# A change to a kernel

A Trainium2 kernel in raw Bass. Each change is traced through the code before it is run; then its result is given, and at the end why.

## The inputs

From the reference program:

~~~python
D_MODEL = 1024
BATCH = 1
SEQ = 4096
DEPTH = 1
DEC_BATCH = 1
DEC_SEQ = 64
PAST_LEN = 4096
CHUNK = 64
RET_HEADS = 4
RET_DK = D_MODEL // 8
RET_DV = D_MODEL // 8
RET_WIDTH = RET_HEADS * RET_DV
ATT_HEAD_DIM = 64
ATT_Q_HEADS = (D_MODEL // 2) // ATT_HEAD_DIM
ATT_KV_HEADS = 2
ATT_GROUP = ATT_Q_HEADS // ATT_KV_HEADS
ATT_WIDTH = ATT_Q_HEADS * ATT_HEAD_DIM
WINDOW = 128
MIX_WIDTH = RET_WIDTH + ATT_WIDTH
IN_WIDTH = (2 * RET_HEADS * RET_DK + RET_HEADS * RET_DV + RET_WIDTH
            + ATT_WIDTH + 2 * ATT_KV_HEADS * ATT_HEAD_DIM + ATT_WIDTH)
ROPE_BASE = 10000.0
NORM_EPS = 1e-6
GN_EPS = 1e-5
kernel_name = "hymba_retention_swa_sink_stream_step"
_drawn_inputs = setup_inputs
def setup_inputs(seed: int = 0) -> dict:
    key = jax.random.key(seed)
    ks = jax.random.split(key, 16)
    f = jnp.float32
    D = D_MODEL
    x_prompt = jax.random.normal(ks[0], (BATCH, SEQ, D), f)
    x_sample = jax.random.normal(ks[1], (DEC_BATCH, DEC_SEQ, D), f)
    c_prompt = jax.random.normal(ks[2], (BATCH, D), f)
    c_sample = jax.random.normal(ks[3], (DEC_BATCH, D), f)
    state_ret = 0.5 * jax.random.normal(ks[4], (DEPTH, DEC_BATCH, RET_HEADS, RET_DK, RET_DV), f)
    cache_k = jax.random.normal(ks[5], (DEPTH, DEC_BATCH, WINDOW, ATT_KV_HEADS, ATT_HEAD_DIM), f)
    cache_v = jax.random.normal(ks[6], (DEPTH, DEC_BATCH, WINDOW, ATT_KV_HEADS, ATT_HEAD_DIM), f)
    norm_g = 1.0 + 0.02 * jax.random.normal(ks[7], (DEPTH, D), f)
    w_ada = 0.5 * jax.random.normal(ks[8], (DEPTH, D, 3 * D), f) * D ** -0.5
    b_ada = 0.01 * jax.random.normal(ks[9], (DEPTH, 3 * D), f)
    w_in = jax.random.normal(ks[10], (DEPTH, D, IN_WIDTH), f) * D ** -0.5
    sink = 0.5 * jax.random.normal(ks[11], (DEPTH, ATT_Q_HEADS), f)
    w_out = jax.random.normal(ks[12], (DEPTH, MIX_WIDTH, D), f) * MIX_WIDTH ** -0.5
    final_g = 1.0 + 0.02 * jax.random.normal(ks[13], (D,), f)
    return {"x_prompt": x_prompt, "x_sample": x_sample, "c_prompt": c_prompt, "c_sample": c_sample,
            "state_ret": state_ret, "cache_k": cache_k, "cache_v": cache_v,
            "norm_g": norm_g, "w_ada": w_ada, "b_ada": b_ada, "w_in": w_in, "sink": sink,
            "w_out": w_out, "final_g": final_g}
def setup_inputs(seed=0):
    import zlib
    import numpy as np
    out = dict(_drawn_inputs(seed))
    spreads = {}
    factors = {'sink': 38.765, 'final_g': 7.524}
    for name, (base, spread) in spreads.items():
        noise = np.random.default_rng([zlib.crc32(name.encode()), seed]).standard_normal(out[name].shape)
        drawn = base * np.exp(spread * noise) if base else spread * noise
        out[name] = __import__('jax').numpy.asarray(drawn.astype(out[name].dtype))
    for name, factor in factors.items():
        out[name] = (out[name] * factor).astype(out[name].dtype)
    return out
~~~

## The kernel

This version passes the check below. Parts that the changes do not touch are left out, as marked.

~~~python
import itertools
from contextlib import ExitStack
import concourse.bass as bass
from concourse import mybir
F32 = mybir.dt.float32
F32R = mybir.dt.float32r
ALU = mybir.AluOpType
ACT = mybir.ActivationFunctionType
P = 128
D = 1024
KC = D // P
SEQ = 4096
NT = SEQ // P
SAMPLE = NT
# ... lines 15 to 28 left out
def build_program(nc, x_prompt, x_sample, c_prompt, c_sample, state_ret, cache_k, cache_v, norm_g, w_ada,
# ... lines 30 to 34 left out
    with ctx:
        def sb(name, shape, dt=F32, where=ctx):
            return where.enter_context(nc.sbuf_tensor(name, shape, dt))
        def sem(name):
            return ctx.enter_context(nc.semaphore(name))
        wh = sb("wh", [P, 4, KC, COLS], F32R)
        wl = sb("wl", [P, 4, KC, COLS], F32R)
        hf = sb("hf", [P, KC, P])
        hh0 = sb("hh0", [P, KC, P], F32R)
        hl0 = sb("hl0", [P, KC, P], F32R)
# ... lines 45 to 61 left out
        stage4 = sb("stage4", [P, 2048], F32, opening)
        opening.close()
        hh1 = sb("hh1", [P, KC, P], F32R, phase_a)
        hl1 = sb("hl1", [P, KC, P], F32R, phase_a)
# ... lines 66 to 93 left out
        c_wide = k_t[:, 0:KC * 32].rearrange("p (k c) -> p k c", k=KC)
        bias_rows = sb("bias_rows", [P, COLS], F32, phase_a)
        phase_a.close()
        wkvh = sb("wkvh", [P, KC, KV], F32R)
        wkvl = sb("wkvl", [P, KC, KV], F32R)
# ... lines 99 to 114 left out
        yh = sb("yh", [P, KC, P], F32R)
        yl = sb("yl", [P, KC, P], F32R)
# ... lines 117 to 130 left out
        sinks = tiny_b[:, 72:80]
        xts = [xt0, xt1]
        hf_flat = hf[:, 0:4, :].rearrange("p k r -> p (k r)")
        hhs, hls = [hh0, hh1], [hl0, hl1]
        stages = [stage01[:, 0], stage01[:, 1], stage23[:, 0], stage23[:, 1], stage4[:, :]]
        bank = [ctx.enter_context(nc.psum_tensor(f"bank{i}", [P, COLS], F32)) for i in range(8)]
        za0, za1, xb0, xb1, qs_b, ky_b, out_b, upd_b = bank
        swap = xb1
        x_banks = (xb0, xb1), (out_b, upd_b)
        qv_b, kg_b, out0_b, out1_b = bank[0:4]
# ... lines 141 to 147 stand in the diff
        w_hi_done, w_lo_done, gate_rows, gate_stored, b_rows_loaded = (
            sem(n) for n in ("w_hi_done", "w_lo_done", "gate_rows", "gate_stored", "b_rows_loaded"))
        x_loaded, rope_loaded, h_stored, yr_stored = (sem(n) for n in ("x_loaded", "rope_loaded", "h_stored", "yr_stored"))
        ssq_done, rstd_mean, rstd_done, xn_done, x_transposed, h_done, hi_done, lo_done = (
            sem(n) for n in ("ssq_done", "rstd_mean", "rstd_done", "xn_done", "x_transposed", "h_done", "hi_done", "lo_done"))
        za_ready = sem("za_ready")
        zq_read, q_done, qt_done, zk_read, k_done, k_transposed, kt_done = (
            sem(n) for n in ("zq_read", "q_done", "qt_done", "zk_read", "k_done", "k_transposed", "kt_done"))
        q_mul, k_mul = sem("q_mul"), sem("k_mul")
        vdec_done, v_done, rg_tanh, rg_done, s_ready, st_done, out_ready, upd_ready, state_done = (
            sem(n) for n in ("vdec_done", "v_done", "rg_tanh", "rg_done", "s_ready", "st_done", "out_ready",
                             "upd_ready", "state_done"))
        gn_stat_done, gn_mv_done, gn_var_done, gn_rstd_done, gn_done, yr_done = (
            sem(n) for n in ("gn_stat_done", "gn_mv_done", "gn_var_done", "gn_rstd_done", "gn_done", "yr_done"))
        state_out, wide_set = sem("state_out"), sem("wide_set")
        rows_cleared, h_front, hi_front, lo_front = sem("rows_cleared"), sem("h_front"), sem("hi_front"), sem("lo_front")
        fixed_loaded, out_tab_loaded, last_yr_loaded, hb_loaded, yr_loaded, cache_loaded, newer_loaded, older_v_loaded, kv_out = (
            sem(n) for n in ("fixed_loaded", "out_tab_loaded", "last_yr_loaded", "hb_loaded", "yr_loaded", "cache_loaded", "newer_loaded",
                             "older_v_loaded", "kv_out"))
        xb_loaded = [sem(f"xb{u}_loaded") for u in range(2)]
        y_stored = [sem(f"y{u}_stored") for u in range(2)]
        b_set, b_split, bh_hi, zb_ready = (sem(n) for n in ("b_set", "b_split", "bh_hi", "zb_ready"))
        kv_done, aq_done, qk_turned, qk_hi, qk_lo, v_shifted, old_turned = (
            sem(n) for n in ("kv_done", "aq_done", "qk_turned", "qk_hi", "qk_lo", "v_shifted", "old_turned"))
        aqk_stored, aqk_loaded, g_stored, g_loaded = (
            sem(n) for n in ("aqk_stored", "aqk_loaded", "g_stored", "g_loaded"))
        p_stored = [sem(f"p{half}_stored") for half in range(2)]
        p_loaded = [sem(f"p{half}_loaded") for half in range(2)]
        sb_ready, max_done, bias_done, sarg_done, exp_done, pt_done, pv_ready = (
            sem(n) for n in ("sb_ready", "max_done", "bias_done", "sarg_done", "exp_done", "pt_done", "pv_ready"))
        ag_tanh, ag_done, den_done, rden_done, gate_scaled, gate_turned, ya_done, ya_hi, ya_lo = (
            sem(n) for n in ("ag_tanh", "ag_done", "den_done", "rden_done", "gate_scaled", "gate_turned", "ya_done",
                             "ya_hi", "ya_lo"))
        yr_turned, first_masked = sem("yr_turned"), sem("first_masked")
        q_stored, q_loaded, q_turned = sem("q_stored"), sem("q_loaded"), sem("q_turned")
        k_stored, k_loaded = sem("k_stored"), sem("k_loaded")
        xn_stored, xp_loaded, x_turned = sem("xn_stored"), sem("xp_loaded"), sem("x_turned")
        yr_hi, yr_split, o0_ready, o1_ready, o0_read, o1_read, x0_added, x1_added = (
            sem(n) for n in ("yr_hi", "yr_split", "o0_ready", "o1_ready", "o0_read", "o1_read", "x0_added", "x1_added"))
        fsq0_done, fsq_done, fsum_done, fmean_done, frstd_done, fin_done = (
            sem(n) for n in ("fsq0_done", "fsq_done", "fsum_done", "fmean_done", "frstd_done", "fin_done"))
        block = ctx.enter_context(nc.Block())
        def wait(eng, s, value):
            if not (isinstance(value, int) and value <= 0):
                eng.wait_ge(s, value)
        def phase_a_over(eng):
            eng.wait_ge(yr_done, SAMPLE + 1)
            eng.wait_ge(yr_stored, 16 * (SAMPLE + 1))
            eng.wait_ge(state_out, 32)
# ... lines 197 to 201 left out
        w_ada_k = w_ada.rearrange("(p k) n -> p k n", k=KC)
        pieces = [("ada", w_ada_k[:, k, 0:2 * D]) for k in range(KC)]
# ... lines 204 to 214 left out
        for n in range(len(pieces)):
            s = n % 4 if n < N_EARLY else n % 2
            if KC + 4 <= n < KC + 8:
                s = (4, 0, 1, 2)[n - KC - 4]
            slot_of.append(s)
            turns[s] += len(pieces[n][1]) if isinstance(pieces[n][1], list) else 1
            turn_of.append(turns[s])
        split_pieces = [n for n, p in enumerate(pieces) if p[0] in ("w", "kv")]
        split_no = {n: i for i, n in enumerate(split_pieces)}
        ada_no = {n: i for i, n in enumerate(n for n, p in enumerate(pieces) if p[0] in ("ada", "gate"))}
        def stage_view(n):
            ap = stages[slot_of[n]]
            if pieces[n][0] == "ada":
                return ap
            width = {"w": COLS, "gate": D, "kv": KV}[pieces[n][0]]
            return ap.rearrange("p (k n) -> p k n", n=width)
# ... lines 231 to 237 stand in the diff
            before = [m for m in range(n) if slot_of[m] == slot_of[n]]
            if before:
                wait_piece_used(eng, before[-1])
            if isinstance(pieces[n][1], list):
                for g, src in enumerate(pieces[n][1]):
                    eng.dma_start(stage_view(n)[g * HD:(g + 1) * HD], src).then_inc(stage_loaded[slot_of[n]], 16)
            else:
                eng.dma_start(stage_view(n), pieces[n][1]).then_inc(stage_loaded[slot_of[n]], 16)
        def arrived(eng, n):
            eng.wait_ge(stage_loaded[slot_of[n]], 16 * turn_of[n])
        def part_of(n, low):
            if pieces[n][0] == "kv":
                return (wkvl if low else wkvh)[:, :, :]
            g, k = pieces[n][2:]
            return (wl if low else wh)[:, g, k:k + 4, :]
        def free_of_phase_a(eng, n):
            if n > N_EARLY:
                eng.wait_ge(za_ready, 4 * SAMPLE + pieces[n][2] + 1)
        def split_hi(act, n):
            arrived(act, n)
            free_of_phase_a(act, n)
# ... lines 259 to 271 stand in the diff
            for t in range(2 * lead):
                slot(t // 2, t % 2)
            with eng.Fori(lead, NT // 2 - 1) as i:
                slot(i, 0)
                slot(i, 1)
            for t in range(NT - 2, last + 1):
                slot(t // 2, t % 2)
        def key_rows(rows):
            return aqk_row[rows, :, P:P + 32]
        def by_blocks(ap):
            return ap.rearrange("p (j e c) -> p e j c", j=4, e=2)
        def blocked(ap):
            return ap.rearrange("p (e j c) -> p e j c", e=2, j=4)
        def h_of(i, t):
            return (yh, yl) if static(i) and t == 1 else (hh0, hl0)
        def y_of(i, t):
            return (hh0, hl0) if static(i) and t == SAMPLE else (yh, yl)
# ... lines 289 to 306 left out
        def static(i):
            return isinstance(i, int)
# ... lines 309 to 311 left out
        def _(sp):
            for c, src in enumerate((c_prompt, c_sample)):
                sp.dma_start(c_in[:, c, :], src.rearrange("b (p k) -> (b p) k", k=KC)).then_inc(c_loaded, 16)
# ... lines 315 to 325 left out
            for n in range(4, FIRST_W + 2):
# ... lines 327 to 329 left out
            for n in range(FIRST_W + 2, FIRST_W + 4):
                load_piece(sp, n)
            sp.wait_ge(h_done, 1)
            sp.wait_ge(h_front, 1)
            sp.dma_start(h_dram[0], hf[:, :, :].rearrange("p k r -> p (k r)")).then_inc(h_stored, 16)
# ... lines 335 to 337 left out
            for n in range(FIRST_W + 4, FIRST_GATE):
                load_piece(sp, n)
            sp.dma_start(decay[:, :], decay_tab).then_inc(decay_loaded, 16)
# ... lines 341 to 345 left out
            def slot(i, u):
                t = 2 * i + u
                if static(i) and t == SAMPLE:
# ... lines 349 to 352 left out
                    sp.dma_start(hf[:, :, :].rearrange("p k r -> p (k r)"), h_dram[0]).then_inc(hb_loaded, 16)
# ... lines 354 to 373 left out
                if not static(i) or t + 1 <= SAMPLE:
                    wait(sp, h_done, t + 2)
                    sp.dma_start(h_dram[t + 1], hf[:, :, :].rearrange("p k r -> p (k r)")).then_inc(h_stored, 16)
                    wait(sp, zk_read, t + 1)
                    sp.dma_start(rope[:, :], rope_tab[t + 1]).then_inc(rope_loaded, 16)
                if static(i) and t == SAMPLE + 1:
                    sp.wait_ge(b_split, 1)
                    sp.dma_start(hf[:, :, :].rearrange("p k r -> p (k r)"), h_dram[1]).then_inc(hb_loaded, 16)
# ... lines 382 to 390 left out
                if static(i) and t < 4:
                    load_piece(sp, FIRST_GATE + t)
# ... lines 393 to 419 left out
            def aqk_out(i, u):
                t = 2 * i + u
                wait(sp, kv_done, t + 1)
# ... lines 423 to 426 left out
                if static(i) and t in (NT - 1, SAMPLE):
                    k_new, v_new = (k_prompt, v_prompt) if t == NT - 1 else (k_sample, v_sample)
                    sp.dma_start(k_new.rearrange("p (b c) -> p b c", b=4), key_rows(slice(0, P))).then_inc(kv_out, 16)
# ... lines 430 to 450 left out
            def slot_b(i, u):
# ... lines 452 to 456 left out
                if not static(i) or 1 <= t < SAMPLE:
                    wait(sp, b_split, t + 1)
                    sp.dma_start(hf[:, :, :].rearrange("p k r -> p (k r)"), h_dram[t + 1]).then_inc(hb_loaded, 16)
                if static(i) and t == SAMPLE:
                    sp.wait_ge(qk_turned, t)
                    sp.dma_start(key_rows(slice(0, HALF)), cache_k[HALF:P, :].rearrange("p (b c) -> p b c", b=4)
# ... lines 463 to 522 left out
        def _(pool):
            nc.gpsimd.memset(c_wide[:, :, :], 0.0).then_inc(wide_set, 1)
            nc.gpsimd.memset(bias_rows[:, :], 0.0).then_inc(rows_cleared, 1)
            nc.gpsimd.memset(neg_half, -0.5)
            nc.gpsimd.memset(norm_eps, NORM_EPS)
            nc.gpsimd.memset(gn_eps, GN_EPS)
            nc.gpsimd.memset(zero, 0.0).then_inc(const_set, 1)
            nc.gpsimd.memset(state[:, :], 0.0).then_inc(const_set, 1)
            def prep(i, u):
                t = 2 * i + u
                wait(pool, ssq_done, t + 1)
                nc.gpsimd.tensor_tensor(meansq, ssq[:, 0:1], norm_eps, ALU.add).then_inc(rstd_mean, 1)
                wait(pool, rstd_mean, t + 1)
                wait(pool, xn_done, t)
# ... lines 537 to 543 stand in the diff
                    wait(pool, gn_done, t - 1)
                    nc.gpsimd.tensor_tensor(gn_var, gn_mv[:, :, 1], gn_eps, ALU.add).then_inc(gn_var_done, 1)
                    wait(pool, gn_var_done, t)
                    nc.gpsimd.tensor_tensor(gn_rstd, gn_var, neg_half[:, 0:4], ALU.pow).then_inc(gn_rstd_done, 1)
                if static(i) and t == NT - 2:
                    pool.wait_ge(xn_done, NT)
# ... lines 550 to 560 stand in the diff
                nc.gpsimd.tensor_tensor(ak[:, 0, :], zero.to_broadcast([P, P]), zero.to_broadcast([P, P]), ALU.add)
            nc.gpsimd.memset(v_prev[:, :], 0.0).then_inc(b_set, 1)
            def slot_b(i, u):
                t = 2 * i + u
                if not static(i) or t >= 3:
                    wait(pool, fsq_done, t - 2)
                    wait(pool, fin_done, t - 3)
                    nc.gpsimd.tensor_tensor(meansq, ssq[:, 0:1], ssq[:, 1:2], ALU.add).then_inc(fsum_done, 1)
                    wait(pool, fsum_done, t - 2)
                    nc.gpsimd.tensor_tensor(meansq, meansq, norm_eps, ALU.add).then_inc(fmean_done, 1)
# ... lines 571 to 581 left out
        def _(act):
# ... lines 583 to 591 left out
            def modulate(i, u, sample=False, chunks=range(KC)):
# ... lines 593 to 600 left out
                if sample:
                    nc.scalar.activation(hf[:, :, 0:HALF], heads(xn[:, :], KC)[:, :, 0:HALF], ACT.Copy)
                for k in chunks:
# ... lines 604 to 608 left out
                    last = nc.scalar.activation(hf[:, k, lo:P], src, ACT.Identity, bias=h_shift[:, k, c:c + 1],
                                                scale=h_scale[:, k, c:c + 1])
                last.then_inc(h_done, 1)
            def split_hb(i, u):
# ... lines 613 to 620 left out
                nc.scalar.activation(h_of(i, t)[0][:, :, :], hf[:, :, :], ACT.Copy).then_inc(bh_hi, 1)
            def slot(i, u):
                t = 2 * i + u
                front = not static(i) or t <= SAMPLE
                back = not static(i) or t >= 1
                nxt = (i + (u + 1) // 2, (u + 1) % 2)
                if not static(i) or t + 1 <= SAMPLE:
                    if not (static(i) and t == 0):
                        square(*nxt)
                    if static(i) and t == 0:
# ... lines 631 to 636 stand in the diff
                    for n in range(B_Q, B_OUT):
                        split_hi(act, n)
                if front:
                    wait(act, vdec_done, t + 1)
                    wait(act, out_ready, t)
                    nc.scalar.activation(v_row[:, :], za0[:, :], ACT.Copy).then_inc(v_done, 1)
                if static(i) and t == SAMPLE + 1:
                    split_hb(0, 0)
                    for n in range(B_OUT, B_OUT_LATE):
                        split_hi(act, n)
                if front:
                    if pe_turns(i, t):
                        wait(act, k_transposed, 2 if t else 1)
                        wait(act, s_ready, t)
                        nc.scalar.activation(k_t[:, :], ky_b[:, :], ACT.Copy).then_inc(kt_done, 1)
                    wait(act, za_ready, 4 * t + 4)
                    wait(act, yr_done, t)
                    nc.scalar.activation(r_gate[:, :], za1[:, :], ACT.Tanh, scale=0.5).then_inc(rg_tanh, 1)
            square(0, 0)
# ... lines 656 to 661 stand in the diff
                split_hi(act, n)
            phase_tiles(act, slot, SAMPLE + 1, lead=3)
            act.wait_ge(out_ready, SAMPLE + 1)
            act.wait_ge(k_done, SAMPLE + 1)
            def softmax(i, u, half):
                t = 2 * i + u
                n = 2 * t + half + 1
                wait(act, bias_done, n)
                wait(act, pt_done, n - 2)
                p_out = p_in[:, half].rearrange("p b (g k c) -> p b g k c", g=2, k=3)
# ... lines 672 to 685 left out
            def kv_rows_out(i, u):
# ... lines 687 to 691 left out
                rows = slice(HALF if static(i) and t == SAMPLE else 0, P)
                nc.scalar.activation(key_rows(rows), kg_b[rows, 0:P].rearrange("p (b c) -> p b c", b=4), ACT.Copy)
                nc.scalar.activation(v_of(i, u)[rows, :], kg_b[rows, P:2 * P], ACT.Copy).then_inc(kv_done, 1)
            def aq_rows_out(i, u):
                t = 2 * i + u
                wait(act, zb_ready, 3 * t + 2)
                for g in range(2):
                    last = nc.scalar.activation(aqk_row[:, 2 * g:2 * g + 2, 0:P].rearrange("p e (j c) -> p e j c", j=4),
                                                by_blocks(qv_b[:, g * KV:(g + 1) * KV]), ACT.Copy)
                last.then_inc(aq_done, 1)
            def gate_tanh(i, u):
# ... lines 703 to 705 left out
                for g in range(2):
                    cols = slice(g * KV, (g + 1) * KV)
                    last = nc.scalar.activation(blocked(a_gates[u][:, cols]), by_blocks(ag_bank(i, t)[:, cols]), ACT.Tanh, scale=0.5)
                last.then_inc(ag_tanh, 1)
            def gated_hi(i, t):
# ... lines 711 to 714 left out
                nc.scalar.activation(y_of(i, t - 2)[0][:, 4:8, :].rearrange("p j (i r) -> p j i r", i=4),
                                     g_t[:, :, :, :].rearrange("p i j r -> p j i r"), ACT.Copy).then_inc(ya_hi, 1)
            def queries_hi(i, u):
# ... lines 718 to 720 left out
                for half in range(2):
                    nc.scalar.activation(pair_of(aq_h, half), queries_f(half), ACT.Copy)
                if static(i) and t == SAMPLE:
                    act.wait_ge(old_turned, 1)
                    nc.scalar.activation(ak_h[:, 0, :], old_keys_t, ACT.Copy)
                nc.scalar.activation(key_slots(ak_h, u).rearrange("p s (i r) -> p s i r", i=4),
                                     aqk_f[:, :, 4, :].unsqueeze(1).to_broadcast([P, 1 + u, 4, 32]),
                                     ACT.Copy).then_inc(qk_hi, 1)
# ... lines 729 to 744 left out
            def slot_b(i, u):
# ... lines 746 to 748 left out
                back = not static(i) or 2 <= t <= SAMPLE + 2
# ... lines 750 to 766 left out
                elif not static(i) or t >= 3:
                    squares_of_row()
                if back:
# ... lines 770 to 772 left out
                elif mid:
# ... lines 774 to 792 left out
        def _(dve):
# ... lines 794 to 801 left out
            V.tensor_scalar(c_silu, c_silu, 0.5, None, ALU.mult).then_inc(c_ready, 1)
            def normalise(i, u):
                t = 2 * i + u
                wait(dve, rstd_done, t + 1)
                V.tensor_scalar(xn[:, :], xt0[:, :], rstd, None, ALU.mult).then_inc(xn_done, 1)
            def turn_x(i, u):
                t = 2 * i + u
                wait(dve, xp_loaded, 4 * 16 * (t - 1))
                V.transpose(xn[:, :], xp[:, :]).then_inc(x_turned, 1)
            def split_h(i, u):
# ... lines 812 to 818 stand in the diff
                t = 2 * i + u
                wait(dve, bh_hi, t + 1)
                V.tensor_tensor(h_of(i, t)[1][:, :, :], hf[:, :, :], h_of(i, t)[0][:, :, :].bitcast(F32),
                                ALU.subtract).then_inc(b_split, 1)
            def decayed_values(t):
                wait(dve, za_ready, 4 * t + 3)
                V.tensor_tensor(heads(v_dec[:, :]), heads(za0[:, :]), vdec.unsqueeze(2).to_broadcast([P, RH, DK]),
                                ALU.mult).then_inc(vdec_done, 1)
            def rotate(t, z, row, zread, mul, done):
                z4 = z[:, :].rearrange("p (h e d) -> p h e d", h=RH, e=2)
# ... lines 829 to 836 left out
            def slot(i, u):
                t = 2 * i + u
                front = not static(i) or t <= SAMPLE
                back = not static(i) or t >= 1
                nxt = (i + (u + 1) // 2, (u + 1) % 2)
                more = not static(i) or t + 1 <= SAMPLE
# ... lines 843 to 846 left out
                if more and not (static(i) and t == 0):
                    normalise(*nxt)
                if back:
                    wait(dve, s_ready, t)
                    wait(dve, out_ready, t - 1)
                    if static(i) and t == 1:
                        dve.wait_ge(decay_loaded, 16)
# ... lines 854 to 865 left out
                if static(i) and t == 0:
                    for n in range(FIRST_W + 4, FIRST_W + 6):
                        split_lo(dve, n)
                if back:
# ... lines 870 to 878 left out
                    for h in range(RH):
                        cols = slice(h * DK, (h + 1) * DK)
# ... lines 881 to 885 left out
                if more and not (static(i) and t == 0):
                    turn_x(*nxt)
                if back:
                    wait(dve, gn_rstd_done, t)
                    wait(dve, yr_stored, 16 * (t - 1))
                    for h in range(RH):
                        cols = slice(h * DK, (h + 1) * DK)
                        last = V.tensor_scalar(r_out[:, cols], out_b[:, cols], gn_mv[:, h, 0:1], gn_rstd[:, h:h + 1],
                                               ALU.subtract, ALU.mult)
                    last.then_inc(gn_done, 1)
                    wait(dve, gn_done, t)
                    wait(dve, rg_done, t)
                    V.scalar_tensor_tensor(r_out[:, :], r_out[:, :], 0.5, r_gate[:, :], ALU.mult, ALU.mult).then_inc(yr_done, 1)
                if front:
                    wait(dve, za_ready, 4 * t + 2)
                    wait(dve, upd_ready, t)
                    wait(dve, q_done, t + 1)
                    rotate(t, za1, k_row, zk_read, k_mul, k_done)
                    if static(i) and t == 0:
                        split_lo(dve, FIRST_W + 6)
                        dve.wait_ge(tab_loaded, 32)
# ... lines 907 to 912 stand in the diff
                    else:
                        wait(dve, q_loaded, 4 * 16 * t)
                        V.transpose(q_t[:, :], q_row[:, :]).then_inc(q_turned, 1)
                        wait(dve, q_turned, t + 1)
# ... lines 917 to 923 stand in the diff
                    for h in range(RH):
                        V.tensor_scalar(state_s[:, h * DK:(h + 1) * DK], state_s[:, h * DK:(h + 1) * DK],
                                        GAMMA[h] ** -HALF, None, ALU.mult)
                if front:
                    if not (static(i) and t == 0):
                        decayed_values(t)
                    if static(i) and t == SAMPLE:
                        for n in range(B_GATE, B_OUT):
                            split_lo(dve, n)
                    wait(dve, rg_tanh, t + 1)
# ... lines 934 to 937 left out
                if static(i) and t == 4:
                    dve.wait_ge(ada_used, KC + 4)
                    dve.wait_ge(b_rows_loaded, 64)
                    for j in range(4):
                        rows = slice(32 * j, 32 * j + 2)
# ... lines 943 to 945 left out
            dve.wait_ge(ada_used, KC)
# ... lines 947 to 960 left out
            last.then_inc(mod_ready, 1)
            dve.wait_ge(mod_ready, 1)
            dve.wait_ge(x_transposed, 1)
            for k in range(KC // 2):
                last = V.tensor_scalar(hf[:, k, :], xb0[:, k * P:(k + 1) * P], h_scale[:, k, 0:1],
                                       h_shift[:, k, 0:1], ALU.mult, ALU.add)
            last.then_inc(h_front, 1)
            front = slice(0, KC // 2)
            dve.wait_ge(h_front, 1)
            V.tensor_copy(hh0[:, front, :], hf[:, front, :]).then_inc(hi_front, 1)
# ... lines 971 to 978 stand in the diff
                split_lo(dve, n)
            normalise(0, 1)
            for n in range(FIRST_W + 2, FIRST_W + 4):
                split_lo(dve, n)
            phase_tiles(dve, slot, SAMPLE + 1, lead=3)
            dve.wait_ge(out_ready, SAMPLE + 1)
            def row_max(i, u, half):
                t = 2 * i + u
                n = 2 * t + half + 1
                wait(dve, sb_ready, n)
                wait(dve, sarg_done, n - 1)
                for g in range(2):
                    if static(i) and t == 0:
                        for outside in (slice(0, P), slice(3 * HALF, 4 * HALF)):
                            V.tensor_scalar(s_banks[2 * half + g][:, outside], s_banks[2 * half + g][:, outside], 0.0, MASKED,
                                            ALU.mult, ALU.add).then_inc(first_masked, 1)
                        dve.wait_ge(first_masked, 4 * half + 2 * g + 2)
                    m = 4 * half + 2 * g
                    last = V.tensor_reduce(s_max[:, m:m + 2], s_banks[2 * half + g][:, 0:6 * HALF].rearrange("p (c k) -> p c k", c=2),
                                           mybir.AxisListType.X, ALU.max)
                last.then_inc(max_done, 1)
                hs = slice(4 * half, 4 * half + 4)
                wait(dve, max_done, n)
                wait(dve, exp_done, n - 2)
                V.scalar_tensor_tensor(s_bias[:, hs], s_max[:, hs], -SCORE_SCALE, neg_sink[:, hs], ALU.mult,
                                       ALU.min).then_inc(bias_done, 1)
                wait(dve, bias_done, n)
                V.tensor_tensor(sink_arg[:, hs], s_bias[:, hs], neg_sink[:, hs], ALU.subtract).then_inc(sarg_done, 1)
# ... lines 1007 to 1012 left out
            def split_yr(i, u):
# ... lines 1014 to 1021 left out
                turned = hf[:, 4:8, :] if static(i) and t == NT - 1 else yr_f
                V.transpose(turned[:, :, :].rearrange("p k r -> p (k r)"),
                            hf_flat if last_one else yr_in[:, :]).then_inc(yr_turned, 1)
                if static(i) and t == NT - 1:
                    row_max(i + 1, 0, 0)
                    row_max(i + 1, 0, 1)
# ... lines 1028 to 1035 left out
                V.tensor_tensor(y_lo[:, 0:4, :], turned[:, :, :], y_hi[:, 0:4, :].bitcast(F32), ALU.subtract).then_inc(yr_split, 1)
# ... lines 1037 to 1044 left out
            def gated_lo(i, t):
# ... lines 1046 to 1048 left out
                V.tensor_tensor(y_lo[:, 4:8, :].rearrange("p j (i r) -> p j i r", i=4), ya,
                                y_hi[:, 4:8, :].rearrange("p j (i r) -> p j i r", i=4).bitcast(F32),
                                ALU.subtract).then_inc(ya_lo, 1)
# ... lines 1052 to 1081 left out
            def queries_lo(i, u):
                t = 2 * i + u
                wait(dve, qk_hi, t + 1)
                for half in range(2):
                    V.tensor_tensor(pair_of(aq_l, half), queries_f(half), pair_of(aq_h, half).bitcast(F32), ALU.subtract)
                if static(i) and t == SAMPLE:
                    dve.wait_ge(old_turned, 1)
                    V.tensor_tensor(ak_l[:, 0, :], old_keys_t, ak_h[:, 0, :].bitcast(F32), ALU.subtract)
                V.tensor_tensor(key_slots(ak_l, u).rearrange("p s (i r) -> p s i r", i=4),
                                aqk_f[:, :, 4, :].unsqueeze(1).to_broadcast([P, 1 + u, 4, 32]),
                                key_slots(ak_h, u).rearrange("p s (i r) -> p s i r", i=4).bitcast(F32),
                                ALU.subtract).then_inc(qk_lo, 1)
# ... lines 1094 to 1116 left out
            def first_tiles():
# ... lines 1118 to 1122 left out
                last.then_inc(const_set, 1)
                dve.wait_ge(const_set, 3)
                split_hb(1, 0)
                gate_of(0, 1)
                row_max(0, 0, 0)
                row_max(0, 0, 1)
                split_yr(0, 0)
                turn_queries(1)
                scale_gate(1, 1)
                queries_lo(0, 1)
# ... lines 1133 to 1140 stand in the diff
                scale_gate(2, 0)
                gate_of(1, 0)
                split_hb(1, 1)
                queries_lo(1, 0)
                dve.wait_ge(out_tab_loaded, 32)
                first_out(1, 0)
                second_out(1, 0)
                turn_p(0, 1, 0)
                turn_p(0, 1, 1)
                turn_gate(2, 0)
            def slot_b(i, u):
# ... lines 1152 to 1154 left out
                back = not static(i) or 2 <= t <= SAMPLE + 2
# ... lines 1156 to 1161 left out
                if back:
                    gated(i, t)
                if mid and not (static(i) and t == SAMPLE + 1):
                    row_max(*prev, 0)
                    row_max(*prev, 1)
                if back:
# ... lines 1168 to 1173 left out
                if back and not (static(i) and t - 2 >= NT - 1):
# ... lines 1175 to 1196 left out
                if back:
# ... lines 1198 to 1209 left out
        def _(pe):
            mm = nc.tensor.matmul
            def dense(out, xh, xl, weights, part=(0, 1, 2), chunks=range(KC), first=True, last=True):
# ... lines 1213 to 1222 left out
            def transpose_x(t):
                pe.wait_ge(xn_done, t + 1)
                for k in range(KC):
# ... lines 1226 to 1230 left out
            for k in range(KC):
# ... lines 1232 to 1234 left out
                for j in range(4):
                    last = mm(out_b[32 * j:32 * j + 32, :], c_wide[:, k, :], stages[slot_of[k]][:, j * COLS:(j + 1) * COLS],
                              start=k == 0, stop=k == KC - 1, tile_position=(0, 32 * j))
# ... lines 1238 to 1242 left out
            def dense_first(out, g):
                if g == 0:
                    pe.wait_ge(w_hi_done, 1)
                    pe.wait_ge(hi_front, 1)
                    dense(out, hh0, hl0, group(0), part=(0,), chunks=range(4), last=False)
                    pe.wait_ge(lo_front, 1)
                    dense(out, hh0, hl0, group(0), part=(2,), chunks=range(4), first=False, last=False)
                    pe.wait_ge(w_hi_done, 2)
                    pe.wait_ge(hi_done, 1)
                    dense(out, hh0, hl0, group(0), part=(0,), chunks=range(4, 8), first=False, last=False)
# ... lines 1253 to 1266 stand in the diff
                wait(pe, b_split, t + 1)
# ... lines 1268 to 1275 stand in the diff
            def slot(i, u):
                t = 2 * i + u
                front = not static(i) or t <= SAMPLE
                back = not static(i) or t >= 1
                first = static(i) and t == 0
                h_hi, h_lo = hhs[u], hls[u]
                if front:
                    if first:
                        dense_first(za0[:, :], 0).then_inc(za_ready, 1)
                    else:
                        wait(pe, lo_done, t + 1)
                        wait(pe, v_done, t)
                        dense(za0[:, :], h_hi, h_lo, group(0)).then_inc(za_ready, 1)
                if back:
# ... lines 1290 to 1292 left out
                    for h in range(RH):
                        c = slice(h * DK, (h + 1) * DK)
# ... lines 1295 to 1298 left out
                    for h in range(RH):
                        c = slice(h * DK, (h + 1) * DK)
# ... lines 1301 to 1304 left out
                    for h in range(RH):
                        c = slice(h * DK, (h + 1) * DK)
# ... lines 1307 to 1310 left out
                if static(i) and t == SAMPLE + 1:
                    dense_kv(0, 0)
                    pe.wait_ge(w_lo_done, split_no[B_GATE - 1] + 1)
                    pe.wait_ge(v_done, SAMPLE + 1)
                    dense(qv_b[:, :], hh0, hl0, group(0)).then_inc(zb_ready, 1)
                    pe.wait_ge(w_lo_done, split_no[B_OUT - 1] + 1)
                    dense(ag_bank(0, 0)[:, :], hh0, hl0, group(1)).then_inc(zb_ready, 1)
                if first:
                    transpose_x(1)
                if front:
# ... lines 1321 to 1325 left out
                    if pe_turns(i, t):
                        wait(pe, q_done, t + 1)
                        wait(pe, st_done, t)
                        for h in range(RH):
                            c = slice(h * DK, (h + 1) * DK)
# ... lines 1331 to 1337 left out
                if front:
                    wait(pe, zk_read, t + 1)
                    early, late = ((0, 2), (1,)) if first else ((0, 1), (2,))
                    if first:
                        pe.wait_ge(w_hi_done, 8)
                    dense(za1[:, :], h_hi, h_lo, group(3), part=early, last=False)
                    if pe_turns(i, t):
                        wait(pe, k_done, t + 1)
                        for h in range(RH):
                            c = slice(h * DK, (h + 1) * DK)
                            last = nc.tensor.transpose(ky_b[:, c], k_row[:, c], ident[:, :])
# ... lines 1349 to 1355 stand in the diff
                        n = FIRST_GATE + s
                        arrived(pe, n)
                        for kk in range(2):
                            for j in range(4):
                                last = mm(xb0[32 * j:32 * j + 2, 0:KV], c_silu[:, 2 * s + kk, :],
                                          stage_view(n)[:, kk, j * KV:(j + 1) * KV], start=s == 0 and kk == 0,
                                          stop=s == 3 and kk == 1, tile_position=(0, 32 * j))
                        last.then_inc(ada_used, 1)
            phase_tiles(pe, slot, SAMPLE + 1, lead=3)
            def scores(i, u):
                t = 2 * i + u
                if static(i) and t == 0:
                    pe.wait_ge(b_set, 2)
                wait(pe, qk_hi, t + 1)
                wait(pe, qk_lo, t + 1)
                for half in range(2):
                    wait(pe, exp_done, 2 * (t - 1) + half + 1)
                    for c in range(2):
                        for n, (q, k) in enumerate(((aq_h, ak_h), (aq_h, ak_l), (aq_l, ak_h))):
                            for g in range(2):
                                rows = slice(g * HD, (g + 1) * HD)
                                last = mm(s_banks[2 * half + g][:, c * 3 * HALF:(c + 1) * 3 * HALF],
                                          q[rows, 2 * half + c, :],
                                          window(k, rows, u, c), start=n == 0, stop=n == 2, tile_position=(g * HD, 0))
                    last.then_inc(sb_ready, 1)
            def weigh(i, u):
# ... lines 1382 to 1387 left out
                wait(pe, kv_done, t + 1)
# ... lines 1389 to 1393 left out
                for c in range(2):
                    v = newer if c else v_prev
                    for g in range(2):
                        cols = slice(g * HD, (g + 1) * HD)
                        mm(weighed(i, t, c)[cols, :], v[:, cols], p_t[:, :, g, 2 * c, :], start=True, stop=False,
                           tile_position=(0, g * HD))
                for g in range(2):
                    cols = slice(g * HD, (g + 1) * HD)
                    for c in range(2):
                        rows = slice(c * HALF, (c + 1) * HALF)
                        v = v_prev if c else newer
                        last = mm(weighed(i, t, c)[cols, :], v[rows, cols], p_t[rows, :, g, 1, :], start=False, stop=True,
                                  tile_position=(c * HALF, g * HD))
                last.then_inc(pv_ready, 1)
            def first_tiles():
                dense_kv(0, 1)
                pe.wait_ge(aq_done, 1)
                dense(qv_b[:, :], *h_of(0, 1), group(0)).then_inc(zb_ready, 1)
                dense(ag_bank(0, 1)[:, :], *h_of(0, 1), group(1)).then_inc(zb_ready, 1)
                scores(0, 0)
# ... lines 1414 to 1425 stand in the diff
                weigh(0, 0)
                pe.wait_ge(ya_done, 1)
                dense(kg_b[:, :], *h_of(1, 2), group(1)).then_inc(zb_ready, 1)
                pe.wait_ge(ya_hi, 1)
                pe.wait_ge(ya_lo, 1)
                dense(out0_b[:, :], *y, group(2), chunks=range(4, 8), first=False).then_inc(o0_ready, 1)
                dense(out1_b[:, :], *y, group(3), chunks=range(4, 8), first=False).then_inc(o1_ready, 1)
                dense_kv(1, 1)
                weigh(0, 1)
            def slot_b(i, u):
# ... lines 1436 to 1438 left out
                back = not static(i) or 2 <= t <= SAMPLE + 2
# ... lines 1440 to 1444 left out
                if mid and not (static(i) and t == SAMPLE + 1):
                    scores(*prev)
                if front:
# ... lines 1448 to 1452 left out
                    wait(pe, kv_done, t + 1)
                    dense(kg_b[:, :], *h_of(i, t), group(1)).then_inc(zb_ready, 1)
                if back:
                    y = y_of(i, t - 2)
                    wait(pe, yr_split, t - 1)
                    if not (static(i) and t > SAMPLE):
# ... lines 1459 to 1463 left out
                        if static(i) and t == SAMPLE:
                            dense(out1_b[:, :], *y, group(3), part=(0, 1), last=False)
                            scores(i, u)
# ... lines 1467 to 1532 left out
~~~

## The check

Each version is built for the chip and then run in the instruction-level simulator with its race detector on. The run must end, and the outputs must be finite and agree with the reference within bounds. A version can fail by a data race, a semaphore race, a deadlock, NaN or inf, wrong values, a read of memory that it has not written, or a refusal by the build. The simulator fills memory that was never written with NaN and refuses most reads of bytes that still belong to an earlier tile. The race detector takes semaphore waits and drains, with what follows from them, as order. Queue order serves between TensorE's matmuls and transposes, except in the row-tile case below; on another engine it does not order a compute instruction's write after an earlier compute instruction's read, whatever the distance. It also counts as data races, when nothing orders them, two engines on one PSUM bank and 32-partition quadrant, reads included; two matmuls from different row tiles of one tiling mode into one bank and quadrant; and two Pool instructions in which different Q7 cores both read or both write the same 16 partitions, the cores being counted from each operand's start partition. A wait on an engine's compute instruction covers its earlier compute instructions. Most reads of SBUF or PSUM bytes last written under another tensor's name are refused, padding included.

## Change 1, to the kernel above

~~~diff
--- before.py
+++ after.py
@@ -141,7 +141,7 @@
         s_banks = bank[4:8]
         c_loaded, mod_loaded, tab_loaded, state_loaded = (sem(n) for n in ("c_loaded", "mod_loaded", "tab_loaded", "state_loaded"))
         stage_loaded = [sem(f"stage{n}_loaded") for n in range(5)]
-        w_rest_done, decay_loaded = sem("w_rest_done"), sem("decay_loaded")
+        decay_loaded = sem("decay_loaded")
         c_tanh, c_ready, const_set, ada_used, mod_rows_out, mod_transposed, mod_ready = (
             sem(n) for n in ("c_tanh", "c_ready", "const_set", "ada_used", "mod_rows_out",
                              "mod_transposed", "mod_ready"))
@@ -231,7 +231,6 @@
         def wait_piece_used(eng, n):
             if n in split_no:
                 eng.wait_ge(w_lo_done, split_no[n] + 1)
-                eng.wait_ge(w_rest_done, min(split_no[n] + 1, 8))
             else:
                 eng.wait_ge(ada_used, ada_no[n] + 1)
         def load_piece(eng, n):
@@ -259,13 +258,8 @@
             nc.scalar.activation(part_of(n, False), stage_view(n), ACT.Copy).then_inc(w_hi_done, 1)
         def split_lo(dve, n):
             dve.wait_ge(w_hi_done, split_no[n] + 1)
-            own = slice(0, 3) if n < FIRST_GATE else slice(None)
-            nc.vector.tensor_tensor(part_of(n, True)[:, own, :], stage_view(n)[:, own, :], part_of(n, False)[:, own, :].bitcast(F32),
+            nc.vector.tensor_tensor(part_of(n, True), stage_view(n), part_of(n, False).bitcast(F32),
                                     ALU.subtract).then_inc(w_lo_done, 1)
-        def split_rest(pool, n):
-            pool.wait_ge(w_hi_done, split_no[n] + 1)
-            nc.gpsimd.tensor_tensor(part_of(n, True)[:, 3:4, :], stage_view(n)[:, 3:4, :], part_of(n, False)[:, 3:4, :].bitcast(F32),
-                                    ALU.subtract).then_inc(w_rest_done, 1)
         FIRST_W, FIRST_GATE = KC, KC + 8
         B_KV, B_Q, B_GATE, B_OUT, B_OUT_LATE = N_EARLY, N_EARLY + 1, N_EARLY + 3, N_EARLY + 5, N_EARLY + 7
         def phase_tiles(eng, slot, last, lead=1):
@@ -537,7 +531,7 @@
                 nc.gpsimd.tensor_tensor(rstd, meansq, neg_half[:, 0:1], ALU.pow).then_inc(rstd_done, 1)
             def slot(i, u):
                 t = 2 * i + u
-                if not static(i) or 1 <= t < SAMPLE:
+                if not static(i) or t + 1 <= SAMPLE:
                     prep(i + (u + 1) // 2, (u + 1) % 2)
                 if not static(i) or t >= 1:
                     wait(pool, gn_mv_done, t)
@@ -550,11 +544,6 @@
                     nc.gpsimd.memset(xt0[0:HALF, :], 0.0).then_inc(b_set, 1)
             pool.wait_ge(const_set, 2)
             prep(0, 0)
-            for n in range(FIRST_W, FIRST_W + 2):
-                split_rest(pool, n)
-            prep(0, 1)
-            for n in range(FIRST_W + 2, FIRST_GATE):
-                split_rest(pool, n)
             phase_tiles(pool, slot, SAMPLE + 1, lead=3)
             pool.wait_ge(out_ready, SAMPLE + 1)
             for ak in (ak_h, ak_l):
@@ -631,6 +620,9 @@
                         for n in range(FIRST_W + 4, FIRST_GATE):
                             split_hi(act, n)
                     modulate(*nxt, sample=static(i) and t + 1 == SAMPLE)
+                    if static(i) and t == 0:
+                        act.wait_ge(h_done, 2)
+                        nc.scalar.activation(hh1[:, :, :], hf[:, :, :], ACT.Copy).then_inc(hi_done, 1)
                 if static(i) and t == NT - 2:
                     split_hi(act, B_KV)
                 if static(i) and t == SAMPLE:
@@ -656,6 +648,8 @@
             split_hi(act, FIRST_W)
             act.wait_ge(mod_ready, 1)
             modulate(0, 0, chunks=range(KC // 2, KC))
+            act.wait_ge(h_done, 1)
+            nc.scalar.activation(hh0[:, KC // 2:KC, :], hf[:, KC // 2:KC, :], ACT.Copy).then_inc(hi_done, 1)
             split_hi(act, FIRST_W + 1)
             square(0, 1)
             for n in range(FIRST_W + 2, FIRST_W + 4):
@@ -812,7 +806,8 @@
                 t = 2 * i + u
                 wait(dve, h_done, t + 1)
                 wait(dve, za_ready, 4 * (t - 1))
-                V.tensor_copy(hhs[u][:, :, :], hf[:, :, :]).then_inc(hi_done, 1)
+                if not (static(i) and t == 1):
+                    V.tensor_copy(hhs[u][:, :, :], hf[:, :, :]).then_inc(hi_done, 1)
                 wait(dve, hi_done, t + 1)
                 V.tensor_tensor(hls[u][:, :, :], hf[:, :, :], hhs[u][:, :, :].bitcast(F32), ALU.subtract).then_inc(lo_done, 1)
             def split_hb(i, u):
@@ -907,6 +902,8 @@
                         decayed_values(0)
                         split_lo(dve, FIRST_W + 7)
                     wait(dve, out_ready, t)
+                    if static(i) and t == 0:
+                        split_h(0, 1)
                     if pe_turns(i, t):
                         wait(dve, q_turned, t + 1)
                         V.tensor_tensor(q_t[:, :], qs_b[:, :], qdec[:, :], ALU.mult).then_inc(qt_done, 1)
@@ -917,7 +914,7 @@
                         V.tensor_tensor(q_t[:, :], q_t[:, :], qdec[:, :], ALU.mult).then_inc(qt_done, 1)
                 if static(i) and t == NT - 2:
                     split_lo(dve, B_KV)
-                if more:
+                if more and not (static(i) and t == 0):
                     split_h(*nxt)
                 if static(i) and t == 0:
                     dve.wait_ge(state_loaded, 16)
@@ -971,8 +968,6 @@
             dve.wait_ge(hi_front, 1)
             V.tensor_tensor(hl0[:, front, :], hf[:, front, :], hh0[:, front, :].bitcast(F32), ALU.subtract).then_inc(lo_front, 1)
             back = slice(KC // 2, KC)
-            dve.wait_ge(h_done, 1)
-            V.tensor_copy(hh0[:, back, :], hf[:, back, :]).then_inc(hi_done, 1)
             dve.wait_ge(hi_done, 1)
             V.tensor_tensor(hl0[:, back, :], hf[:, back, :], hh0[:, back, :].bitcast(F32), ALU.subtract).then_inc(lo_done, 1)
             for n in range(FIRST_W, FIRST_W + 2):
@@ -1133,8 +1128,8 @@
                 turn_p(0, 0, 0)
                 row_max(0, 1, 0)
                 turn_p(0, 0, 1)
+                row_max(0, 1, 1)
                 turn_gate(1, 1)
-                row_max(0, 1, 1)
                 gated(1, 2)
                 gated_lo(1, 2)
                 turn_queries(2)
@@ -1253,14 +1248,12 @@
                     pe.wait_ge(lo_done, 1)
                     dense(out, hh0, hl0, group(0), part=(2,), chunks=range(4, 8), first=False, last=False)
                     pe.wait_ge(w_lo_done, 2)
-                    pe.wait_ge(w_rest_done, 2)
                     return dense(out, hh0, hl0, group(0), part=(1,), first=False)
                 pe.wait_ge(w_hi_done, 2 * g + 2)
                 dense(out, hh0, hl0, group(g), part=(0,), last=False)
                 pe.wait_ge(lo_done, 1)
                 dense(out, hh0, hl0, group(g), part=(2,), first=False, last=False)
                 pe.wait_ge(w_lo_done, 2 * g + 2)
-                pe.wait_ge(w_rest_done, 2 * g + 2)
                 return dense(out, hh0, hl0, group(g), part=(1,), first=False)
             def dense_kv(i, u):
                 t = 2 * i + u
@@ -1268,8 +1261,8 @@
                 if static(i) and t == 0:
                     pe.wait_ge(w_lo_done, split_no[B_KV] + 1)
                     pe.wait_ge(rg_done, SAMPLE + 1)
-                elif static(i) and t == 2:
-                    pe.wait_ge(kv_done, 2)
+                elif static(i) and t in (1, 2):
+                    pe.wait_ge(kv_done, t)
                 else:
                     wait(pe, ag_done, t)
                 dense(kg_b[:, 0:KV], *h_of(i, t), (wkvh, wkvl)).then_inc(zb_ready, 1)
@@ -1349,7 +1342,6 @@
                         last.then_inc(k_transposed, 1)
                     if first:
                         pe.wait_ge(w_lo_done, 8)
-                        pe.wait_ge(w_rest_done, 8)
                     dense(za1[:, :], h_hi, h_lo, group(3), part=late, first=False).then_inc(za_ready, 1)
                 if static(i) and t == 4:
                     for s in range(4):
@@ -1414,12 +1406,12 @@
                 dense_kv(1, 0)
                 pe.wait_ge(aq_done, 2)
                 dense(qv_b[:, :], *h_of(1, 2), group(0)).then_inc(zb_ready, 1)
-                scores(0, 1)
                 y = y_of(1, 0)
                 pe.wait_ge(w_lo_done, len(split_pieces))
                 pe.wait_ge(yr_split, 1)
                 pe.wait_ge(ag_done, 2)
                 dense(out0_b[:, :], *y, group(2), chunks=range(4), last=False)
+                scores(0, 1)
                 dense(out1_b[:, :], *y, group(3), chunks=range(4), last=False)
                 pe.wait_ge(aq_done, 3)
                 pe.wait_ge(kv_done, 3)
~~~

### Trace

1. Hunks in order.
- The `w_rest_done` semaphore goes, and with it its wait in `wait_piece_used`.
- `split_lo` now covers all of each weight piece instead of rows 0:3, and `split_rest` on Pool goes.
- Pool `slot` runs `prep` for t = 0 too; the preamble `prep(0, 1)` and the two `split_rest` loops go.
- ACT gains two copies: hf to `hh1` in slot 0, and the back half of hf to `hh0` in the preamble, both on `hi_done`.
- DVE loses those copies; `split_h(0, 1)` moves ahead of the q_t multiply.
- `row_max(0, 1, 1)` moves before `turn_gate(1, 1)`.
- PE loses its `w_rest_done` waits, `dense_kv(0, 1)` waits `kv_done` 1 instead of `ag_done` 1, and `scores(0, 1)` moves after the first half of out0.

2. Low weight parts. Chunks 0:3 came from DVE and chunk 3 from Pool. Now `part_of(n, True)`, the whole [P, 4, 512] view, is written by DVE before `w_lo_done`. The input operands are SBUF fp32 and the shapes match. PE waits `w_lo_done` 2, 2g+2 and 8, which cover all four chunks. Reload: piece 13 (slot 0) waits for piece 8, `w_lo_done` 1; piece 15 (slot 2) waits for piece 10, `w_lo_done` 3. DVE is now the only low-part reader of a stage, so the dropped waits lose nothing there.

3. Pool `prep`. Formerly `1 <= t < SAMPLE` gave preps 2 to 32, with 0 and 1 in the preamble. Now `t + 1 <= SAMPLE` gives t = 0 to 31, so preps 1 to 32. Each runs once. `prep(0, 1)` waits `ssq_done` 2, from ACT's preamble `square(0, 1)`, and `xn_done` 1. DVE's `normalise(0, 1)` waits `rstd_done` 2. No loop closes there.

4. Counts of `hi_done`. ACT gives 1 (hh0 back) and 2 (hh1); DVE gives 3 from `split_h(1, 0)` on, after its own wait on `hi_done` 2 in `split_h(0, 1)`. The increments are ordered, and every wait has one set of increments that meets it. ACT waits `h_done` 1 before reading hf, which also covers DVE's front half for SP only through `h_front`, and ACT reads only the back half there. DVE's low part follows `hi_done` 1.

5. Deadlock at slot 0? DVE reaches `split_h(0, 1)` after `split_lo` of piece 15, waiting `h_done` 2 and `hi_done` 2. ACT gets there after `split_hi` of 12 to 15 and `modulate(0, 1)`. That needs the turned x of tile 1. PE issues `transpose_x(1)` right after `dense_first(za0, 0)`, which needs only `w_lo_done` 2, and `xn_done` 2 precedes DVE's slot 0. DVE does not hold any of these while it waits. No cycle in the printed lines.

6. What bytes does `hh1` own? The code reads `stage4 = sb("stage4", [P, 2048], F32, opening)`, `opening.close()`, then `hh1` and `hl1`. The space released by `opening` is handed out next: hh1 is 8·128·4 = 4096 bytes, hl1 the same, together 8192, exactly the 2048·4 bytes of stage4. Lines 45 to 61 are unseen, so another opening tensor could shift this; but stage23 cannot be the one under hh1, since gate pieces 18 and 19 still sit in slots 2 and 3 until t = 4 while hh1 is in use. The overlay of hh1 on stage4 is the natural reading.

7. Who uses stage4? `(4, 0, 1, 2)[n - KC - 4]` places piece 12, that is FIRST_W + 4, in slot 4. ACT reads it in `split_hi(12)` and DVE in `split_lo(12)`, the fifth `w_lo_done`. Formerly DVE wrote hh1 late in slot 0, after `decayed_values(0)` had waited `za_ready` 3. Group 2 on PE waits `w_lo_done` 6 (and `w_rest_done` 6), so the old write followed both low-part readers of stage4.

8. Does the new ACT write follow `split_lo(12)`? ACT's printed route:
- `split_hi` of 12 to 15. Arrival of piece 15 carries `w_lo_done` 3, piece 14 carries 2, piece 13 carries 1.
- `modulate(0, 1)`, whose x comes from `transpose_x(1)`. PE has by then seen `w_lo_done` 2, and DVE's `normalise(0, 1)` stands before the split of pieces 10 and 11.
- `act.wait_ge(h_done, 2)`, which is ACT's own increment. It covers ACT's read of stage4 but says nothing of DVE.
The strongest printed knowledge is `w_lo_done` 3, while the reader needs 5. The Trainium skill's architecture page says that engines run in parallel and synchronise only through semaphores, so DVE reaching piece 12 early in practice is not an order. Lines 593 to 600, the waits of `modulate`, are unseen; the hf reuse needs only `lo_done` 1 and `h_stored`, both older than piece 12.

9. The hl1 write in `split_h(0, 1)` stays on DVE and still follows `decayed_values(0)`, hence `za_ready` 3 and `w_lo_done` 6. Only the hh1 half is exposed. The later hf rewrite, `modulate(1, 0)`, is safe against the reads of the `hh1` copy and of DVE's low part if it waits `lo_done` 2, since that follows `hi_done` 2.

10. `dense_kv(0, 1)`. It writes kg_b, read by `kv_rows_out(0, 0)`, which gives `kv_done` 1. The tile 0 gate did not use kg_b, since `dense(ag_bank(0, 0)...)` follows `dense_kv(0, 0)` with no wait on `kv_done`. So the new wait suffices for kg_b. `dense(ag_bank(0, 1)...)` formerly inherited `ag_done` 1; whether it shares a bank with `ag_bank(0, 0)` stands in an unseen line. If it did, that would be another race; distinct banks for the two opening tiles look likelier.

11. `scores(0, 1)` after out0's first half. Its new predecessors are the full `w_lo_done`, `yr_split` 1 and `ag_done` 2. DVE's `gate_of(0, 1)` and `split_yr(0, 0)` stand before `row_max(0, 1, 0)`, and DVE's `slot_b` calls `split_lo` at t = 0 while `first_tiles` holds no `split_lo`, so the last low parts come earlier. Scores go to banks 4 to 7 and out0 to bank 2. `row_max(0, 1, 1)` waits `sb_ready` 4, which needs neither `turn_gate(1, 1)` nor anything after it. It closes.

12. Weighing. Arithmetic, counts and progress hold. The one opening met on the printed lines is ACT's hh1 write against DVE's read of stage4 for piece 12, which no printed wait orders. It depends on the placement of hh1 and on the unseen waits in `modulate`, so a pass remains possible. Forecast: a data race in SBUF in slot 0.

Verdict before the run: it fails with a data race (chance of passing: 41 in 100).

### Result

The version failed with a data race.

~~~text
RaceCondition: Single-core race (core 0)
WRITE(hh1) without proper synchronization with prior op READ(stage4) which is DVE instruction #27, but this WRITE is only synchronized with DVE instructions through #22.
Prior Instruction I-2318 : DVE TensorTensor wait:S[w_hi_done]>=5 out=[dt.float32r@wl_set+8192:[[16384, 128], [1, 2048]]] in=[dt.float32@stage4_set:[[2048, 128], [1, 2048]], dt.float32@wh_set+8192:[[16384, 128], [1, 2048]]] op=AluOpType.subtract  update:S[w_lo_done]++1
Current Instruction I-1464 : ACT Activation wait:S[h_done]>=2 out=[dt.float32r@hh1_set:[[1024, 128], [1, 1024]]] in=[dt.float32@hf_set:[[1024, 128], [1, 1024]], 0, 1, 0] func=ActivationFunctionType.Copy  update:S[hi_done]++1
~~~

## Trying a fix

Step 8 found this fault: the message's earlier read is `split_lo(12)`, which waits `w_hi_done` 5 and raises `w_lo_done` to 5; its write is ACT's new `hh1` copy, ordered with DVE only through #22, not #27. A repair must make that copy wait for `w_lo_done` 5.

~~~diff
--- before.py
+++ after.py
@@ -623,4 +623,5 @@
                     if static(i) and t == 0:
                         act.wait_ge(h_done, 2)
+                        act.wait_ge(w_lo_done, split_no[FIRST_W + 4] + 1)
                         nc.scalar.activation(hh1[:, :, :], hf[:, :, :], ACT.Copy).then_inc(hi_done, 1)
                 if static(i) and t == NT - 2:
~~~

The wait for count 5 puts the copy after DVE's last read of `stage4`. DVE's `split_lo(12)` needs `w_hi_done` 5, which ACT gives before `modulate(0, 1)`, and it precedes `split_h(0, 1)`, so no cycle shows. Later `w_lo_done` increments follow the counted ones on DVE. The remaining risk lies in unseen lines, above all the gate banks behind the changed wait of `dense_kv(0, 1)` and the moved `scores(0, 1)`; a pass is likelier. Chance of passing: 77 in 100.

The patched version passed the check.

The run confirms that a wait for `w_lo_done` 5 ahead of the `hh1` copy satisfies the check; the patched version was not run on a chip. The try said that a repair must use this wait, which is too strict: any order of the copy after `split_lo(12)` that closes no cycle removes this race. The patch cures the fault and keeps the copy on ACT. It gives up only the freedom to start that copy before DVE's `split_lo(12)` ends. The doubt about the gate banks rested on left-out lines; the run raised no objection, but no hunk was tested alone.

## Why change 1 failed

A write into bytes that an earlier tensor held needs an order after that tensor's last reads and writes on every engine; here the rule comes from the message together with the code. Before the change, DVE's `decayed_values(0)` gave that order through PE's waits for group 2. The Trainium skill's architecture page calls unsynced access to the same memory a real hazard, so a chip could compute wrong low weight parts if ACT ran ahead; not run.

The trace in hindsight. Step 8 decided it, and its count of 5 holds. Step 1 is wrong on a side point: the old `own` slice took chunks 0:3, not rows, and only for pieces before `FIRST_GATE`. Step 6 inferred the overlay of `hh1` on `stage4` from the allocation order with lines 45 to 61 unseen; the message confirms that the two overlap. Step 8 left `modulate`'s waits open; the message settles that none of them orders the copy after `split_lo(12)`. Step 9's condition on `hf` rests on left-out lines, and the patched run raised no objection. Step 10 guessed that the two opening tiles' gate banks differ; the patched version keeps `dense_kv(0, 1)` as changed, and that raised no objection in the simulator.

To carry over. When a write moves to another engine, look up which earlier tensor shared its bytes and check that the write in its new place is ordered after that tensor's last reads and writes on every engine, its own included; the old place may have been ordered only by waits met along the way.
